# Two-layer hybrid recurrent attention block with HGRN, GLA and retention heads

A Trainium2 kernel in Tile, and a series of changes to it. Each change is traced through the code, then its result is given.

The kernel runs two layers over one prompt tile and four sample tiles of 128 tokens: HGRN and GLA heads in the first layer, retention heads in the second. Most projection weights stream in by DMA and are split into two `F32R` parts, and `three` adds three matmuls per 128-row chunk of them into PSUM. In the first layer, `row` keeps gated keys and queries in the four planes of `R`, builds in-tile scores over seven block sizes with `merge`, and carries states between tiles with `states`. Generators in `bg` interleave this work with the projections in the fixed issue order of the tensor engine. Semaphores are derived from tracked tile accesses, and a tile takes a slot of its tag once an earlier holder has been released.

## The inputs

The reference program's inputs, by name, type and shape:

~~~text
x_prompt: float32 [1, 128, 1024]
x_sample: float32 [1, 512, 1024]
state_hgrn: float32 [1, 1, 2, 4, 128, 128]
state_gla: float32 [1, 1, 2, 4, 64, 128]
state_ret: float32 [1, 1, 2, 8, 128, 128]
c: float32 [1, 1024]
c_ctx: float32 [1024]
norm_w: float32 [2, 1024]
ada_w: float32 [2, 1024, 3072]
ada_b: float32 [2, 3072]
w_in_even: float32 [1, 1024, 4128]
hgrn_lb: float32 [2, 512]
gla_gk_w: float32 [1, 2, 16, 256]
gla_gk_b: float32 [1, 2, 256]
gn_even: float32 [1, 1024]
w_out_even: float32 [1, 1024, 1024]
w_in_odd: float32 [1, 1024, 4096]
ret_decay: float32 [1, 2, 8]
gn_odd: float32 [1, 1024]
w_out_odd: float32 [1, 1024, 1024]
final_norm_w: float32 [1024]
~~~

## The kernel

This version passes the check below.

~~~python
from collections import deque
from contextlib import ExitStack
import concourse.bass as bass
import concourse.tile as tile
from concourse import mybir
from concourse._compat import with_exitstack
F32 = mybir.dt.float32
F32R = mybir.dt.float32r
U8 = mybir.dt.uint8
I32 = mybir.dt.int32
AF = mybir.ActivationFunctionType
ALU = mybir.AluOpType
PSUM = bass.MemoryType.PSUM
D = 1024
T = 640
KC = 8
NT = 5
GROUPS = ((0, 256), (256, 384))
EPS = 1e-6
LEVELS = (1, 2, 4, 8, 16, 32, 64)
TILE_ORDER = (2, 3, 4, 0, 1)
C_AQ, C_AI, C_AFF, C_AFB, C_AG = 0, 512, 1024, 1536, 2048
C_BQ, C_BK, C_BV, C_BG, C_BL = 2560, 2816, 3072, 3584, 4096
O_Q, O_K, O_V, O_G = 0, 1024, 2048, 3072
FWD_TILES, BWD_TILES = (0, 1, 2, 3), (0, 2, 3, 4)
LOOK = 4
def group_of(t):
    return (0, t * 128) if t < 2 else (1, (t - 2) * 128)
def ap(view, off, dims):
    return bass.AP(tensor=view.tensor, offset=view.offset + off, ap=[list(view.ap[0])] + [list(d) for d in dims])
@with_exitstack
def hybrid_kernel(
    ctx: ExitStack,
    tc: tile.TileContext,
    x_prompt, x_sample, state_hgrn, state_gla, state_ret, c, c_ctx, norm_w, ada_w, ada_b,
    w_in_even, hgrn_lb, gla_gk_w, gla_gk_b, gn_even, w_out_even, w_in_odd, ret_decay, gn_odd,
    w_out_odd, final_norm_w, k_first, k_mask, k_rope, k_lag, k_ramp,
    y_prompt, y_sample, new_hgrn, new_gla, new_ret,
):
    nc = tc.nc
    V, S, G, PE, SP = nc.vector, nc.scalar, nc.gpsimd, nc.tensor, nc.sync
    MUL, ADD, SUB = ALU.mult, ALU.add, ALU.subtract
    const = ctx.enter_context(tc.tile_pool(name="const", bufs=1))
    hp = ctx.enter_context(tc.tile_pool(name="hp", bufs=1))
    wp = ctx.enter_context(tc.tile_pool(name="wp", bufs=9))
    tok = ctx.enter_context(tc.tile_pool(name="tok", bufs=12))
    misc = ctx.enter_context(tc.tile_pool(name="misc", bufs=2))
    psp = ctx.enter_context(tc.tile_pool(name="psp", bufs=8, space=PSUM))
    dram = ctx.enter_context(tc.tile_pool(name="dram", bufs=1, space=bass.MemoryType.DRAM))
    ctx.enter_context(tc.manual_schedule(engines={mybir.EngineType.PE}))
    def ps(name="ps"):
        return psp.tile([128, 512], F32, tag="ps", name=name)
    def tokt(name):
        return tok.tile([128, D], F32, tag="tok", name=name)
    def t25(name):
        return misc.tile([128, T], F32, tag="t25", name=name, bufs=3)
    x_rows = [x_prompt[0]] + [x_sample[0, 128 * i:128 * i + 128, :] for i in range(4)]
    y_rows = [y_prompt[0]] + [y_sample[0, 128 * i:128 * i + 128, :] for i in range(4)]
    bg, low_bg, clock = [], [], [0.0]
    def mm(out, lhsT, rhs, share=1, **kw):
        n = 1
        for _, cnt in rhs.ap[1:]:
            n *= cnt
        clock[0] += (max(n, 256) / 2400.0 if lhsT.dtype == F32R else max(n, 128) / 600.0) / share
        PE.matmul(out, lhsT, rhs, **kw)
    def transpose(out, in_):
        clock[0] += 0.109
        PE.transpose(out, in_, ident[0:in_.shape[0], 0:in_.shape[0]])
    def add_bg(gen, delay=0.0, queue=bg):
        queue.append([gen, clock[0] + delay])
    def step(queue):
        e = queue[0]
        try:
            e[1] = clock[0] + (next(e[0]) or 0.0)
        except StopIteration:
            queue.pop(0)
    def run(gen):
        for _ in gen:
            while bg and bg[0][1] <= clock[0]:
                step(bg)
            if low_bg and low_bg[0][1] <= clock[0]:
                step(low_bg)
    def drain(left=0, queue=bg):
        while len(queue) > left:
            if queue is bg and low_bg and queue[0][1] > clock[0]:
                step(low_bg)
            clock[0] = max(clock[0], queue[0][1]) if queue is low_bg or not low_bg else clock[0] + 0.3
            if queue[0][1] <= clock[0]:
                step(queue)
    cf = const.tile([128, 130], F32, name="cf")
    SP.dma_start(cf, k_first)
    ident, sel = cf[:, 0:128], cf[:, 128:130]
    x_t = [tokt(f"x{t}") for t in range(NT)]
    condr = const.tile([16, 128], F32, name="condr")
    nc.scalar.dma_start(condr[0:8, :], c_ctx.rearrange("(k p) -> k p", p=128))
    nc.scalar.dma_start(condr[8:16, :], c.rearrange("o (k p) -> (o k) p", p=128))
    NV = 76
    O_NW, O_LB, O_GKB, O_AB = (0, 8), 16, 24, (28, 52)
    vrows = const.tile([NV, 128], F32, name="vrows")
    ACTQ = nc.scalar
    ACTQ.dma_start(vrows[0:16, :], norm_w.rearrange("l (k p) -> (l k) p", p=128))
    ACTQ.dma_start(vrows[16:24, :], hgrn_lb.rearrange("l (k p) -> (l k) p", p=128))
    ACTQ.dma_start(vrows[24:28, :], gla_gk_b.rearrange("o d (k p) -> (o d k) p", p=128))
    ACTQ.dma_start(vrows[28:76, :], ada_b.rearrange("l (k p) -> (l k) p", p=128))
    mask = const.tile([128, 7, 128], U8, name="mask")
    mhalf = const.tile([128, 1], F32, name="mhalf")
    V.memset(mhalf, -0.5)
    tiny = const.tile([128, 1], F32, name="tiny")
    V.memset(tiny, 1e-38)
    vecs = const.tile([128, NV], F32, name="vecs")
    condp = const.tile([128, KC, 32], F32, name="condp")
    V.memset(condp, 0.0)
    ab = [const.tile([128, 3, KC, 2], F32, name=f"ab{l}") for l in range(2)]
    def rinv(ssum, n, count):
        v = misc.tile([128, 8], F32, tag="rv", name="rv", bufs=3)
        V.tensor_scalar(v[:, :n], ssum, 1.0 / count, EPS, op0=MUL, op1=ADD)
        r = misc.tile([128, 8], F32, tag="rr", name="rr", bufs=3)
        G.tensor_tensor(r[:, :n], v[:, :n], mhalf.to_broadcast([128, n]), op=ALU.pow)
        return r
    specs, loaded, made = [], {}, [0]
    def spec(src):
        specs.append(src)
        return len(specs) - 1
    def raw_load(src):
        raw = wp.tile([128, 512], F32, tag="raw", name="raw", bufs=4)
        r3 = raw.rearrange("p (a b) -> p a b", a=src.shape[1])
        SP.dma_start(r3, src)
        return raw, r3
    def weights(i):
        while made[0] <= min(i + LOOK, len(specs) - 1):
            n = made[0]
            src = specs[n]
            raw, _ = raw_load(src)
            wh = wp.tile([128, 512], F32R, tag="wh", name="wh", bufs=8)
            S.copy(wh, raw)
            wl = wp.tile([128, 512], F32R, tag="wl", name="wl", bufs=8)
            G.tensor_tensor(wl, raw, wh.bitcast(F32), op=SUB)
            loaded[n] = tuple(w.rearrange("p (a b) -> p a b", a=src.shape[1]) for w in (wh, wl))
            made[0] += 1
        return loaded[i]
    def fm_spec(w, c0):
        w3 = w.rearrange("(k p) n -> p k n", p=128)
        return [spec(w3[:, 4 * j:4 * j + 4, c0:c0 + 128]) for j in range(2)]
    def tm_spec(w, c0):
        w3 = w.rearrange("(k p) n -> p k n", p=128)
        return [spec(w3[:, j:j + 1, c0:c0 + 512]) for j in range(KC)]
    def group_split(name, g):
        n = GROUPS[g][1]
        return tuple(hp.tile([128, KC, n], F32R, tag=f"{p}{g}", name=f"{name}{p}{g}") for p in "hl")
    def three(out, wh, wl, hh, hl, first, last, swap=False):
        for n, (a, b) in enumerate(((wh, hh), (wh, hl), (wl, hh))):
            if swap:
                a, b = b, a
            mm(out, a, b, start=first and n == 0, stop=last and n == 2)
    def proj_fm(ids, act, use):
        for g in (1, 0):
            n = GROUPS[g][1]
            p = ps("pf")
            hh, hl = act[g]
            for k in range(KC):
                wh, wl = weights(ids[k // 4])
                three(p[:, :n], wh[:, k % 4, :], wl[:, k % 4, :], hh[:, k, :], hl[:, k, :], k == 0, k == KC - 1)
                if k % 2 and k < 7:
                    yield
            use(g, p)
            yield
    def proj_tm(ids, act, use, order=TILE_ORDER):
        for t in order:
            g, o = group_of(t)
            hh, hl = act[g]
            p = ps("pt")
            for k in range(KC):
                wh, wl = weights(ids[k])
                three(p, wh[:, 0, :], wl[:, 0, :], hh[:, k, o:o + 128], hl[:, k, o:o + 128],
                      k == 0, k == KC - 1, swap=True)
                if k % 2 and k < 7:
                    yield
            use(t, p)
            yield
    def ada_load(l, col, pool, **kw):
        w3 = ada_w[l].rearrange("(k p) n -> p k n", p=128)
        for h in range(2):
            t = pool.tile([128, 4, 128], F32, name="araw", **kw)
            SP.dma_start(t, w3[:, 4 * h:4 * h + 4, col:col + 128])
            yield h, t
    def ada_mm(p, n, h, w):
        for kk in range(4):
            mm(p[32 * kk:32 * kk + 32, 128 * n:128 * n + 128], condp[:, 4 * h + kk, :], w[:, kk, :],
               share=4, start=h == 0, stop=h == 1)
    def ada_finish(l, p, parts, k0):
        nk = 4 // len(parts)
        row = misc.tile([128, 512], F32, tag="arow", name="arow", bufs=1)
        S.copy(row, p)
        yield 1.0
        q = ps("padv")
        for n in range(4):
            mm(q[:, 2 * n:2 * n + 2], row[:, 128 * n:128 * n + 128], sel, start=True, stop=True)
        qv = q[:, 0:8].rearrange("p (s k c) -> p s k c", s=len(parts), k=nk)
        bias = vecs[:, O_AB[l]:O_AB[l] + 24].rearrange("p (s k) -> p s k", s=3)
        for i, part in enumerate(parts):
            dst = ab[l][:, part, k0:k0 + nk, :]
            V.tensor_tensor(dst, qv[:, i], bias[:, part, k0:k0 + nk].unsqueeze(2).to_broadcast([128, nk, 2]), op=ADD)
            if part == 1:
                V.tensor_scalar(dst, dst, 1.0, None, op0=ADD)
                nw = vecs[:, O_NW[l] + k0:O_NW[l] + k0 + nk]
                V.tensor_tensor(dst, dst, nw.unsqueeze(2).to_broadcast([128, nk, 2]), op=MUL)
    def ada_stream(l, groups):
        def halves():
            for parts, k0 in groups:
                nk = 4 // len(parts)
                for n in range(4):
                    col = 1024 * parts[n // nk] + 128 * (k0 + n % nk)
                    for h, w in ada_load(l, col, wp, tag="araw", bufs=3):
                        yield n, h, w
        src = halves()
        queue = deque([next(src), next(src)])
        for parts, k0 in groups:
            p = ps("pada")
            for _ in range(8):
                nxt = next(src, None)
                if nxt:
                    queue.append(nxt)
                yield 2.0
                ada_mm(p, *queue.popleft())
            yield from ada_finish(l, p, parts, k0)
    gate_tiles = {}
    def gate_rows(l):
        gates = gate_tiles[l] = [tokt(f"gate{l}{cc}") for cc in range(2)]
        for cc in range(2):
            for half in range(2):
                q = ps("pgate")
                for kk in range(4):
                    mm(q[:, 128 * kk:128 * kk + 128],
                       ab[l][:, 2, 4 * half + kk, cc:cc + 1].to_broadcast([128, 128]), ident, start=True, stop=True)
                S.copy(gates[cc][:, 512 * half:512 * half + 512], q)
                yield 1.0
    gated = set()
    def finish_head(l, o, y, gn, col):
        ss = misc.tile([128, 8], F32, tag="ss", name="ss", bufs=3)
        for j, (p, i, _) in enumerate(o):
            junk = misc.tile([128, 128], F32, tag="junk", name="junk", bufs=1)
            S.activation(junk, p[:, 128 * i:128 * i + 128], AF.Square, accum_out=ss[:, j:j + 1])
        r = rinv(ss[:, :len(o)], len(o), 128)
        for j, (p, i, t) in enumerate(o):
            have = (l, col, t) in gated
            gated.add((l, col, t))
            dst = y[t][:, col:col + 128]
            V.scalar_tensor_tensor(dst, p[:, 128 * i:128 * i + 128], r[:, j:j + 1],
                                   dst if have else gn[:, col:col + 128], op0=MUL, op1=MUL)
    def gate_use(l, y, gn, c0):
        def use(t, p):
            sg = misc.tile([128, 512], F32, tag="sg", name="sg")
            S.activation(sg, p, AF.Silu)
            have = [(l, c0 + 128 * n, t) in gated for n in range(4)]
            gated.update((l, c0 + 128 * n, t) for n in range(4))
            for a in range(4):
                if a and have[a] == have[a - 1]:
                    continue
                b = a
                while b < 4 and have[b] == have[a]:
                    b += 1
                dst = y[t][:, c0 + 128 * a:c0 + 128 * b]
                V.tensor_tensor(dst, dst if have[a] else gn[:, c0 + 128 * a:c0 + 128 * b],
                                sg[:, 128 * a:128 * b], op=MUL)
        return use
    def y_transposed(y, act, g):
        off, n = GROUPS[g]
        hh, hl = act[g]
        for k in range(KC):
            p = ps("pyt")
            for i in range(n // 128):
                transpose(p[:, 128 * i:128 * i + 128], y[off // 128 + i][:, 128 * k:128 * k + 128])
            S.copy(hh[:, k, :], p[:, :n])
            V.tensor_tensor(hl[:, k, :], p[:, :n], hh[:, k, :].bitcast(F32), op=SUB)
            yield 0.3
    def rms(x, out):
        ss = misc.tile([128, 8], F32, tag="ss", name="ssx", bufs=3)
        S.activation(out, x, AF.Square, accum_out=ss[:, 0:1])
        return rinv(ss[:, 0:1], 1, D)
    def normed(x, out, junk=None):
        V.tensor_scalar(out, x, rms(x, out if junk is None else junk)[:, 0:1], None, op0=MUL)
    def modulate(l, xn, act, g):
        off, n = GROUPS[g]
        hh, hl = act[g]
        for k in range(KC):
            p = ps("pxt")
            for i in range(n // 128):
                transpose(p[:, 128 * i:128 * i + 128], xn[off // 128 + i][:, 128 * k:128 * k + 128])
            f = t25("hf")
            for a, b, cc in (((0, 128, 0), (128, 256, 1)) if g == 0 else ((0, n, 1),)):
                S.activation(f[:, a:b], p[:, a:b], AF.Identity, scale=ab[l][:, 1, k, cc:cc + 1],
                             bias=ab[l][:, 0, k, cc:cc + 1])
            V.tensor_copy(hh[:, k, :], f[:, :n])
            V.tensor_tensor(hl[:, k, :], f[:, :n], hh[:, k, :].bitcast(F32), op=SUB)
            yield 0.3
    def out_use(l, half, xres, after):
        def use(t, p):
            sl = slice(512 * half, 512 * half + 512)
            tmp = misc.tile([128, 512], F32, tag="sg", name="go")
            V.tensor_tensor(tmp, p, gate_tiles[l][0 if t == 0 else 1][:, sl], op=MUL)
            V.tensor_tensor(xres[t][:, sl], xres[t][:, sl], tmp, op=ADD)
            if half:
                after(t)
        return use
    def states(kv, s, decay, st, out):
        for n in range(3):
            V.scalar_tensor_tensor(s[:, 0, n + 1, :], s[:, 0, n, :], decay(0, n + 1),
                                   kv[0][:, 128 * (n + 1):128 * (n + 2)], op0=MUL, op1=ADD)
            m = 3 - n
            V.scalar_tensor_tensor(s[:, 1, m - 1, :], s[:, 1, m, :], decay(1, m + 1),
                                   kv[1][:, 128 * m:128 * (m + 1)], op0=MUL, op1=ADD)
        for d in range(2):
            S.copy(st[:, d, :], kv[d][:, 0:128])
        ACTQ.dma_start(out, st)
    def kv_products(heads, kt, vcol):
        kv = [ps("pkv") for _ in range(2)]
        for d, tiles in enumerate((FWD_TILES, BWD_TILES)):
            for i, t in enumerate(tiles):
                for (a, b), vc in zip(heads, vcol):
                    mm(kv[d][a:b, 128 * i:128 * i + 128], kt[:, d, i, a:b], v_t[t][:, vc:vc + 128],
                              start=True, stop=True)
        return kv
    def outputs(l, heads, am, vcol, ycol, qd, s, y, gn):
        for g in (1, 0):
            off, n = GROUPS[g]
            os_ = []
            for (a, b), A, vc in zip(heads, am, vcol):
                p = ps("po")
                for i in range(n // 128):
                    t = off // 128 + i
                    o = p[:, 128 * i:128 * i + 128]
                    mm(o, A[:, t, :], v_t[t][:, vc:vc + 128], start=True, stop=t == 0)
                    for d in range(2):
                        if t:
                            mm(o, qd(a, b, d, t), s[a:b, d, t - 1, :], start=False, stop=d == 1)
                os_.append([(p, i, off // 128 + i) for i in range(n // 128)])
            for o, yc in zip(os_, ycol):
                finish_head(l, o, y, gn, yc)
            yield 0.5
    rows_e = ExitStack()
    rows = rows_e.enter_context(tc.tile_pool(name="rows_e", bufs=1))
    w0, w1 = w_in_even[0], w_in_odd[0]
    ids_bv = tm_spec(w0, C_BV)
    ids_b = [(fm_spec(w0, C_BQ + 128 * r), fm_spec(w0, C_BK + 128 * r)) for r in range(2)]
    ids_ai = tm_spec(w0, C_AI)
    ids_h = [[fm_spec(w0, cc + 128 * h) for cc in (C_AQ, C_AFF, C_AFB)] for h in range(4)]
    ids_bg = tm_spec(w0, C_BG)
    ids_ag = tm_spec(w0, C_AG)
    ids_o0 = [tm_spec(w_out_even[0], 512 * half) for half in range(2)]
    ids_v = [tm_spec(w1, O_V + 512 * half) for half in range(2)]
    ids_qk = [(fm_spec(w1, O_Q + 128 * h), fm_spec(w1, O_K + 128 * h)) for h in range(8)]
    ids_g = [tm_spec(w1, O_G + 512 * half) for half in range(2)]
    ids_o1 = [tm_spec(w_out_odd[0], 512 * half) for half in range(2)]
    p = ps("pv")
    transpose(p[:, 0:16], condr)
    S.activation(condp[:, :, 0:2], p[:, 0:16].rearrange("p (c k) -> p k c", c=2), AF.Silu)
    def ada_first(j):
        chunks = []
        for part in range(2):
            for kk in range(2):
                t = tokt("ada").rearrange("p (k n) -> p k n", k=KC)
                col = 1024 * part + 256 * j + 128 * kk
                SP.dma_start(t, ada_w[0].rearrange("(k p) n -> p k n", p=128)[:, :, col:col + 128])
                chunks.append(t)
        return chunks
    def ada_first_mm(chunks):
        p = ps("pada")
        for n, t in enumerate(chunks):
            for h in range(2):
                ada_mm(p, n, h, t[:, 4 * h:4 * h + 4, :])
        return p
    xnt = [rows.tile([128, 4, T], F32, tag="R", name="xnt", bufs=2) for _ in range(2)]
    chunks = ada_first(0)
    for t in range(NT):
        SP.dma_start(x_t[t], x_rows[t])
    weights(ids_bv[0])
    nxt = ada_first(1)
    p = ps("pv")
    transpose(p[:, 0:NV], vrows)
    V.tensor_copy(vecs, p[:, 0:NV])
    junk = rows.tile([128, 2, 4, 128], F32, tag="S", name="junk").rearrange("p a b c -> p (a b c)")
    for t in range(NT):
        normed(x_t[t], x_t[t], junk)
        for half in range(2):
            p = ps("pxt")
            for i in range(4):
                transpose(p[:, 128 * i:128 * i + 128], x_t[t][:, 512 * half + 128 * i:512 * half + 128 * i + 128])
            (V.tensor_copy if half else S.copy)(xnt[half][:, :, 128 * t:128 * t + 128],
                                                p.rearrange("p (k n) -> p k n", k=4))
    act = [group_split("h0", g) for g in range(2)]
    pv = [ps(f"pbv{t}") for t in range(NT)]
    pa = ada_first_mm(chunks)
    for _ in ada_finish(0, pa, (0, 1), 0):
        pass
    def first_h(k):
        f = xnt[k // 4][:, k % 4, :]
        for a, b, cc in ((0, 128, 0), (128, T, 1)):
            V.tensor_scalar(f[:, a:b], f[:, a:b], ab[0][:, 1, k, cc:cc + 1], ab[0][:, 0, k, cc:cc + 1],
                            op0=MUL, op1=ADD)
        for g, (off, n) in enumerate(GROUPS):
            hh, hl = act[g]
            S.copy(hh[:, k, :], f[:, off:off + n])
            V.tensor_tensor(hl[:, k, :], f[:, off:off + n], hh[:, k, :].bitcast(F32), op=SUB)
    first_h(0)
    first_h(1)
    for j in range(4):
        fin = None
        for k in (2 * j, 2 * j + 1):
            wh, wl = weights(ids_bv[k])
            for t in range(NT):
                g, o = group_of(t)
                three(pv[t], wh[:, 0, :], wl[:, 0, :], act[g][0][:, k, o:o + 128], act[g][1][:, k, o:o + 128],
                      k == 0, k == KC - 1, swap=True)
                if j < 3 and k % 2 == 0 and t == 1:
                    fin = ada_finish(0, ada_first_mm(nxt), (0, 1), 2 * j + 2)
                    next(fin)
                    nxt = ada_first(j + 2) if j < 2 else None
                if fin and k % 2 == 0 and t == 4:
                    for _ in fin:
                        pass
                    first_h(2 * j + 2)
                    first_h(2 * j + 3)
    lbv = const.tile([128, 4], F32, name="lbv")
    clb = const.tile([128, 4], F32, name="clb")
    nclb = const.tile([128, 4], F32, name="nclb")
    V.tensor_tensor(lbv, vecs[:, O_LB:O_LB + 4], vecs[:, O_LB + 4:O_LB + 8], op=SUB)
    S.activation(clb, lbv, AF.Sigmoid, scale=-1.0)
    S.activation(lbv, lbv, AF.Sigmoid)
    V.tensor_scalar(nclb, clb, -1.0, None, op0=MUL)
    v_t = [tokt(f"v{t}") for t in range(NT)]
    for t in range(NT):
        V.tensor_copy(v_t[t][:, 512:1024], pv[t])
    mask32 = tokt("mask32").bitcast(I32)[:, 0:896]
    ACTQ.dma_start(mask32, k_mask)
    V.tensor_copy(mask, mask32.rearrange("p (h t) -> p h t", h=7))
    gkw = tokt("gkw")[:, 0:512].rearrange("p (d n) -> p d n", d=2)
    G.memset(gkw, 0.0)
    for gg in range(4):
        for d in range(2):
            ACTQ.dma_start(gkw[32 * gg + 16 * d:32 * gg + 16 * d + 16, d, :], gla_gk_w[0, d])
    wbl = tokt("wbl")[:, 0:256].rearrange("p (k n) -> p k n", k=KC)
    ACTQ.dma_start(wbl, w0.rearrange("(k p) n -> p k n", p=128)[:, :, C_BL:C_BL + 32])
    add_bg(ada_stream(0, [((2,), 0), ((2,), 4)]), queue=low_bg)
    add_bg(ada_stream(1, [((0, 1), 2 * j) for j in range(4)] + [((2,), 0), ((2,), 4)]), queue=low_bg)
    def log_sigmoid(z, lg, n, name):
        np_ = z.shape[0]
        az, e, u, w2, pl = (misc.tile([np_, 16], F32, tag=f"ls{i}", name="ls" + name, bufs=1)[:, :n] for i in range(5))
        S.activation(az, z, AF.Abs)
        S.activation(e, az, AF.Sigmoid, scale=-1.0)
        S.activation(u, az, AF.Sigmoid)
        V.reciprocal(u, u)
        V.tensor_tensor(e, e, u, op=MUL)
        V.tensor_scalar(u, e, 2.0, None, op0=ADD)
        V.reciprocal(u, u)
        V.tensor_tensor(u, u, e, op=MUL)
        V.tensor_tensor(w2, u, u, op=MUL)
        V.tensor_scalar(pl, w2, 1.0 / 17.0, None, op0=MUL)
        for m in (15, 13, 11, 9, 7, 5, 3):
            V.scalar_tensor_tensor(pl, pl, 1.0 / m, w2, op0=ADD, op1=MUL)
        V.scalar_tensor_tensor(pl, pl, 1.0, u, op0=ADD, op1=MUL)
        V.tensor_scalar(lg, z, 0.0, None, op0=ALU.min)
        V.scalar_tensor_tensor(lg, pl, -2.0, lg, op0=MUL, op1=ADD)
    def exp_neg(x, r):
        S.activation(r, x, AF.Sigmoid, scale=-1.0)
        S.activation(x, x, AF.Sigmoid)
        V.reciprocal(r, r)
        V.tensor_tensor(x, x, r, op=MUL)
    dk = const.tile([128, 32], F32, name="dk")
    pt = dram.tile([8, 128, 257], F32, name="pt")
    def decays():
        zb = misc.tile([128, 16], F32, tag="zb", name="zb", bufs=1)
        ACTQ.dma_start(zb, ret_decay.rearrange("o d h -> o (d h)").to_broadcast([128, 16]))
        z8 = misc.tile([8, 2], F32, tag="z8", name="z8", bufs=1)
        ACTQ.dma_start(z8, ret_decay.rearrange("o d h -> (o h) d"))
        lags = tokt("lags")
        ACTQ.dma_start(lags[:, 0:2], k_ramp)
        ACTQ.dma_start(lags[0:8, 2:773], k_lag)
        lg = misc.tile([128, 16], F32, tag="lg", name="lg", bufs=1)
        log_sigmoid(zb, lg, 16, "b")
        for d in range(2):
            V.tensor_scalar(dk[:, 8 * d:8 * d + 8], lg[:, 8 * d:8 * d + 8], lags[:, d:d + 1], None, op0=MUL)
        V.tensor_scalar(dk[:, 16:32], lg, 128.0, None, op0=MUL)
        rk = misc.tile([128, 32], F32, tag="rk", name="rk", bufs=1)
        exp_neg(dk, rk)
        l8 = misc.tile([8, 2], F32, tag="l8", name="l8", bufs=1)
        log_sigmoid(z8, l8, 2, "r")
        tab, rt = t25("tab")[0:8, 0:257], t25("rt")[0:8, 0:257]
        V.tensor_scalar(tab, lags[0:8, 2:259], l8[:, 0:1], None, op0=MUL)
        V.scalar_tensor_tensor(tab, lags[0:8, 259:516], l8[:, 1:2], tab, op0=MUL, op1=ADD)
        exp_neg(tab, rt)
        V.tensor_tensor(tab, tab, lags[0:8, 516:773], op=ADD)
        ACTQ.dma_start(pt, tab.unsqueeze(1).to_broadcast([8, 128, 257]))
    def prepare(R, q, g1):
        G.tensor_tensor(R[:, 2, :], q, g1[:, 0, :], op=MUL)
        G.tensor_tensor(R[:, 1, :], q, g1[:, 1, :], op=MUL)
    def row(q, g1, R, diag, heads, vcol, ycol, s0, out, y_t, gn):
        rf = R.rearrange("p a t -> p (a t)")
        s = rows.tile([128, 2, 4, 128], F32, tag="S", name="S")
        for d, n in ((0, 0), (1, 3)):
            ACTQ.dma_start(s[:, d, n, :], s0[d])
        am = [rows.tile([128, NT, 128], F32, tag="A", name="A", bufs=2) for _ in heads]
        g = [g1]
        def scores(kmat, qv):
            xs = [[ps("px") for _ in GROUPS] for _ in heads]
            for t in TILE_ORDER:
                gr, o = group_of(t)
                for (a, b), x in zip(heads, xs):
                    mm(x[gr][:, o:o + 128], kmat[a:b, 128 * t:128 * t + 128], qv(a, b, 128 * t),
                       share=len(heads), start=True, stop=True)
            return [(A[:, off // 128:(off + n) // 128, :], x[gr][:, :n].rearrange("p (t s) -> p t s", s=128))
                    for A, x in zip(am, xs) for gr, (off, n) in reversed(list(enumerate(GROUPS)))]
        def kmix(h):
            km = t25("km")
            S.copy(km.rearrange("p (n b h) -> p n b h", b=2, h=h),
                   ap(rf, 0, ([2 * h, T // (2 * h)], [3 * T + h, 2], [1, h])))
            return km
        def merge(h):
            nb, nn = T // (2 * h), T // h
            th = g[0].rearrange("p d n -> p (d n)")
            late = ap(rf, 2 * T + h, ([T, 2], [2 * h, nb], [1, h]))
            V.tensor_tensor(late, late, ap(th, 0, ([nn, 2], [2, nb], [0, h])), op=MUL)
            early = ap(rf, 0, ([T, 2], [2 * h, nb], [1, h]))
            V.tensor_tensor(early, early, ap(th, 1, ([nn, 2], [2, nb], [0, h])), op=MUL)
            t2 = rows.tile([128, 2, nb], F32, tag=f"T{2 * h}", name=f"T{2 * h}")
            G.tensor_tensor(t2, ap(th, 0, ([nn, 2], [2, nb])), ap(th, 1, ([nn, 2], [2, nb])), op=MUL)
            g[0] = t2
        km = kmix(1)
        kmat, dscale = diag
        for A, x in scores(kmat, lambda a, b, o: q[a:b, o:o + 128]):
            S.activation(A, x, AF.Copy, scale=dscale)
        for n, h in enumerate(LEVELS):
            xs = scores(km, lambda a, b, o: ap(rf[a:b], T + o, ([2 * h, 64 // h], [T + h, 2], [1, h])))
            merge(h)
            if h < 64:
                km = kmix(2 * h)
            for A, x in xs:
                V.copy_predicated(A, mask[:, n, :].unsqueeze(1).to_broadcast(list(A.shape)), x)
            yield D_LEVEL
        kt = tokt("kt").rearrange("p (d t n) -> p d t n", d=2, t=4)
        for d, (idx, tiles) in enumerate(((0, FWD_TILES), (3, BWD_TILES))):
            p = ps("pkt")
            for i, t in enumerate(tiles):
                transpose(p[:, 128 * i:128 * i + 128], R[:, idx, 128 * t:128 * t + 128])
            S.copy(kt[:, d], p.rearrange("p (t n) -> p t n", t=4))
        yield D_KT
        kv = kv_products(heads, kt, vcol)
        st = rows.tile([128, 2, 128], F32, tag="st", name="st")
        t128 = g[0]
        states(kv, s, lambda d, t: t128[:, d, t:t + 1], st, out)
        yield D_KV
        yield from outputs(0, heads, am, vcol, ycol, lambda a, b, d, t: R[a:b, 2 - d, 128 * t:128 * t + 128], s, y_t, gn)
    def new_R():
        return rows.tile([128, 4, T], F32, tag="R", name="R", bufs=2)
    def new_q():
        return rows.tile([128, T], F32, tag="q", name="q", bufs=2)
    def new_g():
        return rows.tile([128, 2, T], F32, tag="T1", name="T1", bufs=2)
    gla = []
    for r in range(2):
        R, q = new_R(), new_q()
        def use_bq(g, p, q=q):
            off, n = GROUPS[g]
            S.activation(q[:, off:off + n], p[:, :n], AF.Copy, scale=0.125)
        def use_bk(g, p, R=R):
            off, n = GROUPS[g]
            V.tensor_copy(R[:, 0, off:off + n], p[:, :n])
            S.copy(R[:, 3, off:off + n], p[:, :n])
        run(proj_fm(ids_b[r][0], act, use_bq))
        run(proj_fm(ids_b[r][1], act, use_bk))
        gla.append((R, q, new_g()))
    low = t25("low")
    for g, (off, n) in enumerate(GROUPS):
        p = ps("plow")
        for k in range(KC):
            gg = k % 4
            for part in range(2):
                mm(p[32 * gg:32 * gg + 32, :n], wbl[:, k, :], act[g][part][:, k, :].bitcast(F32), share=4,
                   start=k < 4 and part == 0, stop=k >= 4 and part == 1)
        S.copy(low[:, off:off + n], p[:, :n])
    def gla_gates(r):
        R, q, g1 = gla[r]
        e = R[:, 1:3, :]
        for d in range(2):
            b = vecs[:, O_GKB + 2 * d + r:O_GKB + 2 * d + r + 1]
            for g, (off, n) in enumerate(GROUPS):
                p = ps("pz")
                mm(p[:, :n], gkw[:, d, 128 * r:128 * r + 128], low[:, off:off + n], start=True, stop=True)
                S.activation(e[:, d, off:off + n], p[:, :n], AF.Abs, bias=b)
                V.tensor_scalar(g1[:, d, off:off + n], p[:, :n], b, 0.0, op0=ADD, op1=ALU.min)
        S.activation(e, e, AF.Exp, scale=-1.0)
        S.activation(e, e, AF.Ln, bias=1.0)
        V.tensor_tensor(g1, g1, e, op=SUB)
        y0 = [t25("y0") for d in range(2)]
        for d in range(2):
            S.activation(y0[d], g1[:, d, :], AF.Exp, scale=1.0 / 16.0)
        for d in range(2):
            S.activation(e[:, d, :], y0[d], AF.Ln, bias=tiny)
        V.scalar_tensor_tensor(e, g1, 1.0 / 16.0, e, op0=MUL, op1=SUB)
        for d in range(2):
            V.scalar_tensor_tensor(g1[:, d, :], e[:, d, :], 1.0, y0[d], op0=ADD, op1=MUL)
        prepare(R, q, g1)
    gla_gates(0)
    gla_gates(1)
    decays()
    y_t = [tokt(f"y{t}") for t in range(NT)]
    gn = tokt("gn")
    ACTQ.dma_start(gn, gn_even[0:1, :].to_broadcast([128, D]))
    for r in range(2):
        R, q, g1 = gla[r]
        s0 = [state_gla[0, 0, d, 2 * r:2 * r + 2].rearrange("h k v -> (h k) v") for d in range(2)]
        cols = [512 + 256 * r, 640 + 256 * r]
        add_bg(row(q, g1, R, (R[:, 0, :], 2.0), [(0, 64), (64, 128)], cols, cols, s0,
                   new_gla[0, 0, :, 2 * r:2 * r + 2].rearrange("d h k v -> (h k) d v"), y_t, gn), D_GLA + 8.0 * r)
    def v_use(t, p):
        S.copy(v_t[t][:, 0:512], p)
    run(proj_tm(ids_ai, act, v_use))
    for h in range(4):
        q = new_q()
        def use_aq(g, p, q=q):
            off, n = GROUPS[g]
            S.activation(q[:, off:off + n], p[:, :n], AF.Silu)
        run(proj_fm(ids_h[h][0], act, use_aq))
        drain(1)
        g1 = new_g()
        def use_af(d, g1=g1):
            def use(g, p):
                off, n = GROUPS[g]
                S.activation(g1[:, d, off:off + n], p[:, :n], AF.Sigmoid)
            return use
        run(proj_fm(ids_h[h][1], act, use_af(0)))
        run(proj_fm(ids_h[h][2], act, use_af(1)))
        R = new_R()
        V.tensor_scalar(ap(R.rearrange("p a t -> p (a t)"), 0, ([3 * T, 2], [1, T])), g1,
                        nclb[:, h:h + 1], clb[:, h:h + 1], op0=MUL, op1=ADD)
        V.tensor_scalar(g1, g1, clb[:, h:h + 1], lbv[:, h:h + 1], op0=MUL, op1=ADD)
        ks = t25("ks")
        G.tensor_tensor(ks, R[:, 0, :], R[:, 3, :], op=ADD)
        prepare(R, q, g1)
        add_bg(row(q, g1, R, (ks, 1.0), [(0, 128)], [128 * h], [128 * h], [state_hgrn[0, 0, d, h] for d in range(2)],
                   new_hgrn[0, 0, :, h].rearrange("d k v -> k d v"), y_t, gn), D_PREP)
    run(proj_tm(ids_bg, act, gate_use(0, y_t, gn, 512)))
    run(proj_tm(ids_ag, act, gate_use(0, y_t, gn, 0)))
    drain()
    xres = [tokt(f"xr{t}") for t in range(NT)]
    for t in TILE_ORDER:
        SP.dma_start(xres[t], x_rows[t])
    yact = [None, group_split("y0", 1)]
    for _ in y_transposed(y_t, yact, 1):
        pass
    for _ in gate_rows(0):
        pass
    rows_e.close()
    x1 = dram.tile([NT, 128, D], F32, name="x1")
    xn1 = {}
    def after0(t):
        SP.dma_start(x1[t], xres[t])
        xn1[t] = tokt("xn")
        normed(xres[t], xn1[t])
    def out_and_next(l, ids, y, yact, xres, after, nxt):
        yact[0] = group_split(f"y{l}", 0)
        add_bg(y_transposed(y, yact, 0))
        run(proj_tm(ids[0], yact, out_use(l, 0, xres, after), order=(2, 3, 4)))
        drain()
        run(proj_tm(ids[0], yact, out_use(l, 0, xres, after), order=(0, 1)))
        run(proj_tm(ids[1], yact, out_use(l, 1, xres, after), order=(2, 3, 4, 0)))
        if nxt:
            nxt()
        run(proj_tm(ids[1], yact, out_use(l, 1, xres, after), order=(1,)))
        drain()
    act1 = [None, None]
    def next1():
        act1[1] = group_split("h1", 1)
        add_bg(modulate(1, xn1, act1, 1), 1.0)
    out_and_next(0, ids_o0, y_t, yact, xres, after0, next1)
    drain(queue=low_bg)
    rows = ctx.enter_context(tc.tile_pool(name="rows_o", bufs=1))
    cs = rows.tile([128, 2, 512], F32, name="cs")
    ACTQ.dma_start(cs, k_rope.rearrange("p (c t) -> p c t", c=2))
    cos, sin = cs[:, 0, :], cs[:, 1, :]
    dm3 = rows.tile([128, 8, 128], F32, name="dm3")
    ACTQ.dma_start(dm3, bass.AP(tensor=pt.tensor, offset=pt.offset + 128, ap=[[256, 128], [128 * 257, 8], [1, 128]]))
    qdec = [rows.tile([128, 8, 128], F32, name=f"qdec{d}") for d in range(2)]
    for d, off in enumerate((129, 0)):
        ACTQ.dma_start(qdec[d], bass.AP(tensor=pt.tensor, offset=pt.offset + off, ap=[[0, 128], [128 * 257, 8], [1, 128]]))
    gn1 = tokt("gn1")
    ACTQ.dma_start(gn1, gn_odd[0:1, :].to_broadcast([128, D]))
    v1_t = [tokt(f"v1{t}") for t in range(NT)]
    y1 = [tokt(f"y1{t}") for t in range(NT)]
    v_t[:] = v1_t
    def v1_use(half):
        def use(t, p):
            S.copy(v1_t[t][:, 512 * half:512 * half + 512], p)
        return use
    run(proj_tm(ids_v[0], act1, v1_use(0), order=(2,)))
    act1[0] = group_split("h1", 0)
    add_bg(modulate(1, xn1, act1, 0), 1.0)
    run(proj_tm(ids_v[0], act1, v1_use(0), order=(3, 4)))
    drain()
    run(proj_tm(ids_v[0], act1, v1_use(0), order=(0, 1)))
    run(proj_tm(ids_v[1], act1, v1_use(1)))
    def rope(h, qk):
        rot = rows.tile([128, 2, 512], F32, tag="rot", name="rot", bufs=1)
        for b in range(4):
            ACTQ.dma_start(rot[32 * b:32 * b + 32], qk[32 * (b ^ 1):32 * (b ^ 1) + 32, :, 128:T])
        lat = qk[:, :, 128:T]
        V.tensor_tensor(lat, lat, cos.unsqueeze(1).to_broadcast([128, 2, 512]), op=MUL)
        G.tensor_tensor(rot, rot, sin.unsqueeze(1).to_broadcast([128, 2, 512]), op=MUL)
        V.tensor_tensor(lat, lat, rot, op=ADD)
        qd = rows.tile([128, 2, 4, 128], F32, tag="qd", name="qd")
        for d in range(2):
            G.tensor_tensor(qd[:, d], qk[:, 0, 128:T].rearrange("p (t n) -> p t n", t=4),
                            qdec[d][:, h, :].unsqueeze(1).to_broadcast([128, 4, 128]), op=MUL)
        return qd
    def ret_row(h, qk, qd):
        s = rows.tile([128, 2, 4, 128], F32, tag="S", name="S")
        for d, n in ((0, 0), (1, 3)):
            ACTQ.dma_start(s[:, d, n, :], state_ret[0, 0, d, h])
        A = rows.tile([128, NT, 128], F32, tag="A", name="A", bufs=2)
        kt = tokt("kt").rearrange("p (d t n) -> p d t n", d=2, t=4)
        for g in (1, 0):
            off, n = GROUPS[g]
            p, pk = ps("px"), ps("pkt")
            for i in range(n // 128):
                t = off // 128 + i
                mm(p[:, 128 * i:128 * i + 128], qk[:, 1, 128 * t:128 * t + 128], qk[:, 0, 128 * t:128 * t + 128],
                   start=True, stop=True)
            for i in range(n // 128):
                t = off // 128 + i
                transpose(pk[:, 128 * i:128 * i + 128], qk[:, 1, 128 * t:128 * t + 128])
            V.tensor_tensor(A[:, off // 128:(off + n) // 128, :], p[:, :n].rearrange("p (t s) -> p t s", s=128),
                            dm3[:, h, :].unsqueeze(1).to_broadcast([128, n // 128, 128]), op=MUL)
            p3 = pk[:, :n].rearrange("p (t s) -> p t s", s=128)
            for d, (dst, src) in enumerate((((2, 4), (0, 2)), ((1, 4), (0, 3))) if g else (((0, 2), (0, 2)), ((0, 1), (0, 1)))):
                S.activation(kt[:, d, dst[0]:dst[1], :], p3[:, src[0]:src[1], :], AF.Copy,
                             scale=dk[:, 8 * d + h:8 * d + h + 1])
        yield D_KT
        kv = kv_products([(0, 128)], kt, [128 * h])
        st = rows.tile([128, 2, 128], F32, tag="st", name="st")
        states(kv, s, lambda d, t: dk[:, 16 + 8 * d + h:17 + 8 * d + h], st, new_ret[0, 0, :, h].rearrange("d k v -> k d v"))
        yield D_KV
        yield from outputs(1, [(0, 128)], [A], [128 * h], [128 * h], lambda a, b, d, t: qd[:, d, t - 1, :], s, y1, gn1)
    for h in range(8):
        drain(1)
        qk = rows.tile([128, 2, T], F32, tag="qk", name="qk", bufs=3)
        def use_q1(g, p, qk=qk):
            off, n = GROUPS[g]
            S.copy(qk[:, 0, off:off + n], p[:, :n])
        def use_k1(g, p, qk=qk):
            off, n = GROUPS[g]
            S.activation(qk[:, 1, off:off + n], p[:, :n], AF.Copy, scale=128.0 ** -0.5)
        run(proj_fm(ids_qk[h][0], act1, use_q1))
        run(proj_fm(ids_qk[h][1], act1, use_k1))
        add_bg(ret_row(h, qk, rope(h, qk)), D_ROPE)
    run(proj_tm(ids_g[0], act1, gate_use(1, y1, gn1, 0)))
    run(proj_tm(ids_g[1], act1, gate_use(1, y1, gn1, 512)))
    drain()
    xres1 = [tokt(f"xr1{t}") for t in range(NT)]
    for t in TILE_ORDER:
        SP.dma_start(xres1[t], x1[t])
    yact1 = [None, group_split("y1", 1)]
    for _ in y_transposed(y1, yact1, 1):
        pass
    for _ in gate_rows(1):
        pass
    fw = tokt("fw")
    ACTQ.dma_start(fw, final_norm_w.unsqueeze(0).to_broadcast([128, D]))
    def after1(t):
        yo = tokt("yo")
        r = rms(xres1[t], yo)
        V.scalar_tensor_tensor(yo, xres1[t], r[:, 0:1], fw, op0=MUL, op1=MUL)
        SP.dma_start(y_rows[t], yo)
    out_and_next(1, ids_o1, y1, yact1, xres1, after1, None)
D_LEVEL, D_KT, D_KV, D_GLA, D_PREP, D_ROPE = 3.2, 2.0, 2.0, 16.0, 6.0, 9.0
_INS = ['x_prompt', 'x_sample', 'state_hgrn', 'state_gla', 'state_ret', 'c', 'c_ctx', 'norm_w', 'ada_w', 'ada_b',
        'w_in_even', 'hgrn_lb', 'gla_gk_w', 'gla_gk_b', 'gn_even', 'w_out_even', 'w_in_odd', 'ret_decay', 'gn_odd',
        'w_out_odd', 'final_norm_w']
_OUTS = [(1, 128, 1024), (1, 512, 1024), (1, 1, 2, 4, 128, 128), (1, 1, 2, 4, 64, 128), (1, 1, 2, 8, 128, 128)]
def _constants():
    import numpy as np
    i = np.arange(128)
    first = np.zeros((128, 130), np.float32)
    first[:, 0:128] = np.eye(128)
    for g in range(4):
        for cc in range(2):
            first[32 * g + cc, 128 + cc] = 1.0
    mask = np.stack([((i[:, None] // (2 * h)) == (i[None, :] // (2 * h))) & ((i[:, None] // h) != (i[None, :] // h))
                     for h in LEVELS], 1).astype(np.int32).reshape(128, 7 * 128)
    t = np.arange(512)
    inv = (np.float32(10000.0) ** (-np.arange(0, 64, 2, dtype=np.float32) / np.float32(64))).astype(np.float32)
    pos = np.where(i[:, None] < 64, t[None, :] // 64, t[None, :] % 64).astype(np.float32)
    ang = (pos * inv[i % 32][:, None]).astype(np.float32).astype(np.float64)
    rope = np.concatenate([np.cos(ang), np.sin(ang) * np.where(i % 64 < 32, -1.0, 1.0)[:, None]], 1).astype(np.float32)
    j = np.arange(-128, 129)
    lag = np.tile(np.concatenate([np.maximum(j, 0), np.maximum(-j, 0), j == 0]).astype(np.float32), (8, 1))
    ramp = np.stack([127 - i, i], 1).astype(np.float32)
    return [("k_first", first), ("k_mask", mask), ("k_rope", rope), ("k_lag", lag), ("k_ramp", ramp)]
def kernel(**inputs):
    import numpy as np
    import concourse.bacc as bacc
    from concourse.bass_utils import run_bass_kernel_spmd
    nc = bacc.Bacc("TRN2", target_bir_lowering=False, num_devices=1)
    arrays, args = {}, []
    for name, a in [(n, inputs[n]) for n in _INS] + _constants():
        a = np.ascontiguousarray(a)
        arrays[f"in_{name}_dram"] = a
        args.append(nc.dram_tensor(f"in_{name}_dram", a.shape, mybir.dt.from_np(a.dtype), kind="ExternalInput").ap())
    for i, shape in enumerate(_OUTS):
        args.append(nc.dram_tensor(f"out_{i}_dram", shape, F32, kind="ExternalOutput").ap())
    with tile.TileContext(nc) as tc:
        hybrid_kernel(tc, *args)
    r = run_bass_kernel_spmd(nc, [arrays], core_ids=[0])
    return tuple(r.results[0][f"out_{i}_dram"] for i in range(len(_OUTS)))
~~~

## The check

Each version is built for the chip and then run in the instruction-level simulator with its race detector on. The run must end, and the outputs must be finite and agree with the reference within bounds. A version can fail by a data race (a PSUM bank conflict among them), a semaphore race, a deadlock, NaN or inf, wrong values, a read of memory that it has not written, or a refusal by the build. The simulator fills memory that was never written with NaN and refuses most reads of bytes that still belong to an earlier tile. Tile gives a tile its slot at its first write; tiles of one tag take their slots in the order in which the code first writes them, while other ready work may be reordered; a deadlock over slots is found when the kernel is built.

## Change 1, to the kernel above

~~~diff
--- before.py
+++ after.py
@@ -491,8 +491,8 @@
         V.tensor_tensor(tab, tab, lags[0:8, 516:773], op=ADD)
         ACTQ.dma_start(pt, tab.unsqueeze(1).to_broadcast([8, 128, 257]))
     def prepare(R, q, g1):
-        G.tensor_tensor(R[:, 2, :], q, g1[:, 0, :], op=MUL)
-        G.tensor_tensor(R[:, 1, :], q, g1[:, 1, :], op=MUL)
+        G.tensor_tensor(R[:, 1, :], q, g1[:, 0, :], op=MUL)
+        G.tensor_tensor(R[:, 2, :], q, g1[:, 1, :], op=MUL)
     def row(q, g1, R, diag, heads, vcol, ycol, s0, out, y_t, gn):
         rf = R.rearrange("p a t -> p (a t)")
         s = rows.tile([128, 2, 4, 128], F32, tag="S", name="S")
~~~

The change makes `prepare` write the product with `g1[:, 0, :]` into plane 1 of `R` and the product with `g1[:, 1, :]` into plane 2. Two things are to be checked: whether the query view given to `scores` and the slices `late` and `early` in `merge` take each plane with its own direction, and whether `R[a:b, 2 - d, ...]` gives `outputs` the queries of direction `d`.

`g1[:, 0, :]` holds forward gates and `g1[:, 1, :]` backward ones; they come from different weights (`C_AFF` and `C_AFB`, or `gkw[:, d, ...]`). The query view starts at `T + o` with step `T + h`, so early halves come from plane 1 and late halves from plane 2. `kmix` gives early keys from plane 0 and late keys from plane 3. In `merge`, `late` scales plane 2 by `th[0, 2j]` and `early` scales plane 1 by `th[1, 2j + 1]`. The query view and `merge` treat plane 2 as forward, yet it now starts from the backward gate. At h = 1, token 2j + 1 scores key 2j with its backward gate where the forward recurrence needs its forward gate.

`2 - d` is 2 for d = 0, so plane 2 meets `s[a:b, 0, ...]`. After seven merges it carries forward gates of the earlier tokens in its tile and the backward gate of its own token; plane 1 is mixed the other way. Planes 0 and 3 feed `kt`, so first-layer states stay right, but `y_t` is wrong, and `x1` carries the error into the second layer.

Verdict: it gives wrong values.

Result: the version gave wrong values.

~~~text
output 0 (1, 128, 1024): relative error 4.264e-02 (under 2e-2 is asked for); farthest at (0, 26, 717): 0.4044719934463501 for -1.0181119441986084
output 1 (1, 512, 1024): relative error 4.172e-02 (under 2e-2 is asked for); farthest at (0, 0, 59): 4.876842021942139 for 7.134535312652588
output 2 (1, 1, 2, 4, 128, 128): relative error 7.516e-07 (under 2e-2 is asked for); farthest at (0, 0, 0, 1, 2, 100): -0.5677807331085205 for -0.5677767992019653
output 3 (1, 1, 2, 4, 64, 128): relative error 8.967e-07 (under 2e-2 is asked for); farthest at (0, 0, 0, 3, 35, 22): -17.809246063232422 for -17.809221267700195
output 4 (1, 1, 2, 8, 128, 128): relative error 2.371e-02 (under 2e-2 is asked for); farthest at (0, 0, 0, 5, 78, 90): -0.03918305039405823 for -0.28748229146003723
~~~

## Change 2, to the kernel above

~~~diff
--- before.py
+++ after.py
@@ -491,8 +491,8 @@
         V.tensor_tensor(tab, tab, lags[0:8, 516:773], op=ADD)
         ACTQ.dma_start(pt, tab.unsqueeze(1).to_broadcast([8, 128, 257]))
     def prepare(R, q, g1):
-        G.tensor_tensor(R[:, 2, :], q, g1[:, 0, :], op=MUL)
-        G.tensor_tensor(R[:, 1, :], q, g1[:, 1, :], op=MUL)
+        G.tensor_tensor(R[:, 1, :], q, g1[:, 0, :], op=MUL)
+        G.tensor_tensor(R[:, 2, :], q, g1[:, 1, :], op=MUL)
     def row(q, g1, R, diag, heads, vcol, ycol, s0, out, y_t, gn):
         rf = R.rearrange("p a t -> p (a t)")
         s = rows.tile([128, 2, 4, 128], F32, tag="S", name="S")
@@ -517,10 +517,10 @@
         def merge(h):
             nb, nn = T // (2 * h), T // h
             th = g[0].rearrange("p d n -> p (d n)")
-            late = ap(rf, 2 * T + h, ([T, 2], [2 * h, nb], [1, h]))
-            V.tensor_tensor(late, late, ap(th, 0, ([nn, 2], [2, nb], [0, h])), op=MUL)
-            early = ap(rf, 0, ([T, 2], [2 * h, nb], [1, h]))
-            V.tensor_tensor(early, early, ap(th, 1, ([nn, 2], [2, nb], [0, h])), op=MUL)
+            keys = ap(rf, 0, ([3 * T + h, 2], [2 * h, nb], [1, h]))
+            V.tensor_tensor(keys, keys, ap(th, 1, ([nn - 1, 2], [2, nb], [0, h])), op=MUL)
+            queries = ap(rf, T + h, ([T - h, 2], [2 * h, nb], [1, h]))
+            V.tensor_tensor(queries, queries, ap(th, 0, ([nn + 1, 2], [2, nb], [0, h])), op=MUL)
             t2 = rows.tile([128, 2, nb], F32, tag=f"T{2 * h}", name=f"T{2 * h}")
             G.tensor_tensor(t2, ap(th, 0, ([nn, 2], [2, nb])), ap(th, 1, ([nn, 2], [2, nb])), op=MUL)
             g[0] = t2
@@ -529,7 +529,7 @@
         for A, x in scores(kmat, lambda a, b, o: q[a:b, o:o + 128]):
             S.activation(A, x, AF.Copy, scale=dscale)
         for n, h in enumerate(LEVELS):
-            xs = scores(km, lambda a, b, o: ap(rf[a:b], T + o, ([2 * h, 64 // h], [T + h, 2], [1, h])))
+            xs = scores(km, lambda a, b, o: ap(rf[a:b], 2 * T + o, ([2 * h, 64 // h], [h - T, 2], [1, h])))
             merge(h)
             if h < 64:
                 km = kmix(2 * h)
@@ -548,7 +548,7 @@
         t128 = g[0]
         states(kv, s, lambda d, t: t128[:, d, t:t + 1], st, out)
         yield D_KV
-        yield from outputs(0, heads, am, vcol, ycol, lambda a, b, d, t: R[a:b, 2 - d, 128 * t:128 * t + 128], s, y_t, gn)
+        yield from outputs(0, heads, am, vcol, ycol, lambda a, b, d, t: R[a:b, 1 + d, 128 * t:128 * t + 128], s, y_t, gn)
     def new_R():
         return rows.tile([128, 4, T], F32, tag="R", name="R", bufs=2)
     def new_q():
~~~

The change swaps the two query planes of `R` in `prepare` and rewrites `merge`, the query view and the plane index for `outputs`. Two things are to be checked: whether `keys` and `queries` in `merge` meet the half-blocks and factors of `th` that belong to their directions, and whether the view with step `h - T` and the index `1 + d` select the planes that `prepare` fills.

`prepare` now puts forward queries in plane 1 and backward queries in plane 2; forward keys are in plane 0 and backward keys in plane 3. `keys` starts at 0 and steps `3 * T + h`: plane 0 early halves, then plane 3 late halves. Its factors start at 1 and step `nn - 1`, giving `th[0, 2j + 1]` and `th[1, 2j]`. `queries` starts at `T + h` and steps `T - h` to 2T: plane 1 late halves, then plane 2 early halves, with `th[0, 2j]` and, at offset `nn + 1`, `th[1, 2j + 1]`. Each half is scaled by the other half's gates in its own direction. The two in-place products touch disjoint planes, and `scores` is issued before `merge(h)`.

The view starts at `2 * T + o`, plane 2 early. The step `h - T` leads to T + h + o, plane 1 late; at h = 1 that is 1280 + o, then 641 + o. Early backward queries meet late plane 3 keys and late forward queries meet early plane 0 keys. `1 + d` gives plane 1 to `s[a:b, 0, ...]` and plane 2 to `s[a:b, 1, ...]`, so all readers follow the planes `prepare` fills.

Verdict: it passes the check.

Result: the version passed the check.

## Change 3, on top of change 2

~~~diff
--- before.py
+++ after.py
@@ -704,11 +704,11 @@
             ACTQ.dma_start(rot[32 * b:32 * b + 32], qk[32 * (b ^ 1):32 * (b ^ 1) + 32, :, 128:T])
         lat = qk[:, :, 128:T]
         V.tensor_tensor(lat, lat, cos.unsqueeze(1).to_broadcast([128, 2, 512]), op=MUL)
-        G.tensor_tensor(rot, rot, sin.unsqueeze(1).to_broadcast([128, 2, 512]), op=MUL)
+        V.tensor_tensor(rot, rot, sin.unsqueeze(1).to_broadcast([128, 2, 512]), op=MUL)
         V.tensor_tensor(lat, lat, rot, op=ADD)
-        qd = rows.tile([128, 2, 4, 128], F32, tag="qd", name="qd")
+        qd = rows.tile([128, 2, 4, 128], F32, tag="qd", name="qd", bufs=2)
         for d in range(2):
-            G.tensor_tensor(qd[:, d], qk[:, 0, 128:T].rearrange("p (t n) -> p t n", t=4),
+            V.tensor_tensor(qd[:, d], qk[:, 0, 128:T].rearrange("p (t n) -> p t n", t=4),
                             qdec[d][:, h, :].unsqueeze(1).to_broadcast([128, 4, 128]), op=MUL)
         return qd
     def ret_row(h, qk, qd):
~~~

The change moves the `rot` and `qd` multiplications in `rope` from `nc.gpsimd` to `nc.vector` and gives the tag `qd` two slots. Two things are to be checked: whether the second `qd` slot fits in SBUF beside the other tiles then allocated, and whether each `qd` is built from the finished `lat` and stays intact until `outputs` of its head has read it.

Per partition, `hp` takes 40,960 bytes, `wp` 47,104, `tok` 12 × 4,096 = 49,152, `const` under 4,500 and `misc` under 15,300. `rows_e.close()` comes before `rows_o` opens. In `rows_o`, `cs`, `dm3`, `qdec`, `rot`, `S`, `A`, `st` and `qk` take 46,080, and two `qd` slots take 8,192. The sum is below 211,300. The Trainium skill's page "SBUF — State Buffer" leaves about 208 KiB, or 212,992 bytes, so the second slot fits.

The four `rot` loads read `qk` before the first `lat` product overwrites it. The `rot` product reads what those loads wrote, the add reads both products, and each `qd` product reads `qk[:, 0, 128:T]`, which is plane 0 of `lat`. These accesses are tracked, so semaphores order them on `nc.vector` too.

`drain(1)` at the top of head h leaves only the row of head h - 1, so the `outputs` matmuls of head h - 2 are all issued before `rope(h, qk)`. The new `qd` takes that head's slot after those reads finish, and none of them needs the new tile; head h - 1 keeps the other slot.

Verdict: it passes the check.

Result: the version passed the check.

## Change 4, on top of change 3

~~~diff
--- before.py
+++ after.py
@@ -491,8 +491,8 @@
         V.tensor_tensor(tab, tab, lags[0:8, 516:773], op=ADD)
         ACTQ.dma_start(pt, tab.unsqueeze(1).to_broadcast([8, 128, 257]))
     def prepare(R, q, g1):
-        G.tensor_tensor(R[:, 1, :], q, g1[:, 0, :], op=MUL)
-        G.tensor_tensor(R[:, 2, :], q, g1[:, 1, :], op=MUL)
+        G.tensor_tensor(R[:, 2, :], q, g1[:, 0, :], op=MUL)
+        G.tensor_tensor(R[:, 1, :], q, g1[:, 1, :], op=MUL)
     def row(q, g1, R, diag, heads, vcol, ycol, s0, out, y_t, gn):
         rf = R.rearrange("p a t -> p (a t)")
         s = rows.tile([128, 2, 4, 128], F32, tag="S", name="S")
~~~

The change makes `prepare` write the product with `g1[:, 0, :]` into plane 2 of `R` and the product with `g1[:, 1, :]` into plane 1. Two things are to be checked: whether `queries` in `merge` and the view at `2 * T + o` pair each plane with the direction it holds, and whether `R[a:b, 1 + d, ...]` gives `outputs` the queries that belong to `s[a:b, d, ...]`.

`prepare` now leaves `q` times the forward gate in plane 2 and `q` times the backward gate in plane 1. `queries` starts at `T + h`: it scales late halves of plane 1 by `th[0, 2j]`, forward totals, and early halves of plane 2 by `th[1, 2j + 1]`, backward totals. The view at `2 * T + o` takes early halves from plane 2, which meet backward keys of plane 3, and through `h - T` late halves from plane 1, which meet forward keys of plane 0. At h = 1, token 2j scores key 2j + 1 with its forward gate where the backward recurrence needs its backward gate. The gates come from different weights, `C_AFF` and `C_AFB` or `gkw[:, d, ...]`, so the scores differ.

`1 + d` is 1 for d = 0, so plane 1 meets `s[a:b, 0, ...]`. After seven merges it holds forward gates of earlier tokens in the tile but the backward gate of its own token. `keys` scales only planes 0 and 3, so first-layer states are right, while `y_t`, then `x1` and everything the second layer derives from it, are wrong.

Verdict: it gives wrong values.

Result: the version gave wrong values.

~~~text
output 0 (1, 128, 1024): relative error 4.264e-02 (under 2e-2 is asked for); farthest at (0, 26, 717): 0.4044719934463501 for -1.0181117057800293
output 1 (1, 512, 1024): relative error 4.172e-02 (under 2e-2 is asked for); farthest at (0, 0, 59): 4.8768415451049805 for 7.134552478790283
output 2 (1, 1, 2, 4, 128, 128): relative error 8.290e-07 (under 2e-2 is asked for); farthest at (0, 0, 1, 0, 121, 62): 0.9931926727294922 for 0.9931894540786743
output 3 (1, 1, 2, 4, 64, 128): relative error 1.037e-06 (under 2e-2 is asked for); farthest at (0, 0, 0, 1, 54, 92): 20.615507125854492 for 20.615537643432617
output 4 (1, 1, 2, 8, 128, 128): relative error 2.371e-02 (under 2e-2 is asked for); farthest at (0, 0, 0, 5, 78, 90): -0.03918305039405823 for -0.2874807119369507
~~~

## Change 5, to the kernel above

~~~diff
--- before.py
+++ after.py
@@ -704,11 +704,11 @@
             ACTQ.dma_start(rot[32 * b:32 * b + 32], qk[32 * (b ^ 1):32 * (b ^ 1) + 32, :, 128:T])
         lat = qk[:, :, 128:T]
         V.tensor_tensor(lat, lat, cos.unsqueeze(1).to_broadcast([128, 2, 512]), op=MUL)
-        G.tensor_tensor(rot, rot, sin.unsqueeze(1).to_broadcast([128, 2, 512]), op=MUL)
+        V.tensor_tensor(rot, rot, sin.unsqueeze(1).to_broadcast([128, 2, 512]), op=MUL)
         V.tensor_tensor(lat, lat, rot, op=ADD)
-        qd = rows.tile([128, 2, 4, 128], F32, tag="qd", name="qd")
+        qd = rows.tile([128, 2, 4, 128], F32, tag="qd", name="qd", bufs=2)
         for d in range(2):
-            G.tensor_tensor(qd[:, d], qk[:, 0, 128:T].rearrange("p (t n) -> p t n", t=4),
+            V.tensor_tensor(qd[:, d], qk[:, 0, 128:T].rearrange("p (t n) -> p t n", t=4),
                             qdec[d][:, h, :].unsqueeze(1).to_broadcast([128, 4, 128]), op=MUL)
         return qd
     def ret_row(h, qk, qd):
~~~

The change issues the products into `rot` and `qd` in `rope` on `nc.vector` instead of `nc.gpsimd`, and sets `bufs=2` for `qd`. Two things are to be checked: whether `rows_o` with another `qd` slot stays within SBUF, and whether the order from the `rot` loads through `lat` to `qd`, and on to the reads in `outputs`, is kept for every head.

`qd` is `[128, 2, 4, 128]` in fp32, 4,096 bytes per partition, so its tag grows to 8,192 and `rows_o` to 54,272. Beside it stand `hp` with 40,960, `wp` with 47,104, `tok` with 49,152, `const` below 4,500 and `misc` below 15,300; `rows_e` is already closed. That is under 211,300 bytes, within the about 208 KiB that the Trainium skill's page "SBUF — State Buffer" leaves usable.

The loads into `rot` read `qk` and are followed by the product with `cos` into `lat`, the product with `sin` into `rot`, their sum into `lat` and the two `qd` products. Each step shares bytes with one before it, so a tracked dependency orders it. All operands start at partition 0, so no input pair starts in different quadrants, the hazard that the Trainium skill's page "VectorE: DVE Perf Modes" describes.

`bg` is first in, first out, and `drain(1)` finishes tracing head h - 2 before `rope(h, qk)` runs. For its slot, head h's `qd` therefore waits only for matmuls already issued, while head h - 1 has the other slot. Every head's `outputs` sees its own `qd`.

Verdict: it passes the check.

Result: the version passed the check.
